# A change to a kernel

A Trainium2 kernel in raw Bass. Each change is traced through the code before it is run; then its result is given, and at the end why.

## The inputs

From the reference program:

~~~python
D_MODEL = 1024
BATCH = 1
SEQ = 256
DEPTH = 1
DEC_BATCH = 8
DEC_SEQ = 4
PAST_LEN = 2048
PAGE_SIZE = 128
LRU_WIDTH = D_MODEL
LRU_HEADS = 16
LRU_HEAD_DIM = LRU_WIDTH // LRU_HEADS
CONV_WIDTH = 4
LRU_C = 8.0
POOL_WIDTH = D_MODEL
POOL_WINDOWS = (2, 4, 8, 16)
POOL_GROUPS = len(POOL_WINDOWS)
POOL_GROUP_DIM = POOL_WIDTH // POOL_GROUPS
POOL_BUF = max(POOL_WINDOWS) - 1
N_EXPERTS = 32
TOP_K = 4
D_EXPERT = D_MODEL
SWIGLU_LIMIT = 7.0
SWIGLU_ALPHA = 1.702
PLE_DIM = 256
EPS = 1e-6
IN_COLS = LRU_WIDTH + POOL_WIDTH + 2 * D_MODEL
kernel_name = "hybrid_rglru_pool_moe_decode_step"
~~~

The reference program's inputs, by name, type and shape:

~~~text
x_prompt: float32 [1, 256, 1024]
x_sample: float32 [8, 4, 1024]
p_prompt: float32 [1, 1, 256, 256]
p_sample: float32 [1, 8, 4, 256]
state_lru_h: float32 [1, 8, 1024]
state_conv: float32 [1, 8, 3, 1024]
state_pool: float32 [1, 8, 15, 1024]
g_mix: float32 [1, 1024]
w_in: float32 [1, 1024, 4096]
conv_w: float32 [1, 4, 1024]
conv_b: float32 [1, 1024]
w_rg_a: float32 [1, 16, 64, 64]
b_rg_a: float32 [1, 1024]
w_rg_x: float32 [1, 16, 64, 64]
b_rg_x: float32 [1, 1024]
lru_lambda: float32 [1, 1024]
pool_w: float32 [1, 4, 256, 256]
pool_scale: float32 [1, 1024]
w_proj_a: float32 [1, 1024, 1024]
w_proj_b: float32 [1, 1024, 1024]
w_out: float32 [1, 1024, 1024]
g_moe: float32 [1, 1024]
w_router: float32 [1, 1024, 32]
b_router: float32 [1, 32]
w_gate_up: float32 [1, 32, 1024, 2048]
b_gate_up: float32 [1, 32, 2048]
w_down: float32 [1, 32, 1024, 1024]
b_down: float32 [1, 32, 1024]
g_ple: float32 [1, 1024]
w_ple_gate: float32 [1, 1024, 1024]
w_ple: float32 [1, 256, 1024]
g_ple_post: float32 [1, 1024]
g_final: float32 [1024]
~~~

## The kernel

This version passes the check below. Parts that the changes do not touch are left out, as marked.

~~~python
from contextlib import ExitStack
import concourse.bass as bass
from concourse import mybir
ALU = mybir.AluOpType
ACT = mybir.ActivationFunctionType
AX = mybir.AxisListType
F32 = mybir.dt.float32
BF16 = mybir.dt.bfloat16
I32 = mybir.dt.int32
U32 = mybir.dt.uint32
P = 128
D = 1024
KC = D // P
SEQ = 256
DB, DS = 8, 4
NTOK = SEQ + DB * DS
TT = 3
ROWS = [128, 128, 32]
TAIL = 48
CONV = 4
PB = 15
# ... lines 22 to 25 left out
EPS = 1e-6
NE = 32
TOPK = 4
CAP = 64
PASSES = -(-NTOK // CAP)
NCH = NE * PASSES
LIMIT, ALPHA = 7.0, 1.702
XA_W = (CONV - 1) + SEQ + DB * (CONV - 1 + DS)
XC_W = XA_W - (CONV - 1)
XB_W = PB + SEQ + DB * (PB + DS)
SLOTS = 8
FRONT = [("in", 0, 0), ("in", 2, 1), ("in", 4, 2), ("in", 1, 3), ("in", 3, 4), ("in", 5, 5),
         ("in", 6, 0), ("in", 7, 1), ("b", 0, 2), ("b", 1, 3), ("a", 0, 4), ("a", 1, 5),
         ("out", 0, 0), ("out", 1, 1)]
MOE_SLOT = [6, 7, 2, 3, 4, 5, 0, 1]
CHUNK_BANK = {"gate": 0, "hT": 0, "xT": 1, "up": 1, "x": 2, "out": 2}
# ... lines 42 to 47 stand in the diff
BIAS_PARTS = 3
BIAS_ROWS = BIAS_PARTS * NE
V_GMIX, V_CW, V_CB, V_BRA, V_BRX, V_LAM, V_PS, V_GMOE, V_GPLE = 0, 8, 40, 48, 56, 64, 72, 80, 88
NVEC = 96
def front_pieces():
    uses, turn = [0] * SLOTS, {}
    for w, j, s in FRONT:
        turn[(w, j)] = (s, uses[s])
# ... lines 56 to 66 left out
def plan_psum():
    turns, uses = {}, [0] * 8
    ring, at = [0, 1, 2, 7], [0]
    def take(name, bank=None):
        if bank is None:
            bank = ring[at[0] % 4]
            at[0] += 1
        turns[name] = (bank, uses[bank])
        uses[bank] += 1
# ... lines 76 to 81 left out
    at[0] = 1
    order = z_order()
    for n, c in enumerate(order):
# ... lines 85 to 88 left out
        if gates_behind(n) is not None:
            for i in range(4):
                take(("gate", gates_behind(n), i), 3 + i)
        if pool_behind(n) is not None:
            for e in range(2):
                take(("pool", pool_behind(n), e))
# ... lines 95 to 110 stand in the diff
        take(name, 4 + i % 4)
    return turns, uses
def plan_tail():
    names = []
    for kind in ("x2T", "pg"):
        names += [(kind, t, h) for t in range(TT) for h in range(2)]
    return {name: (n % 8, n // 8) for n, name in enumerate(names)}
def chunk_turn(kind, n):
    turn = {"gate": 0, "hT": 1, "xT": 0, "up": 1, "x": -1, "out": 2}[kind]
    return CHUNK_BANK[kind], (max(0, 2 * n + turn) if isinstance(n, int) else n * 2 + turn)
# ... lines 121 to 127 stand in the diff
                 w_gate_up, b_gate_up, w_down, b_down, g_ple, w_ple_gate, w_ple, g_ple_post, g_final,
                 y_prompt, y_sample, h_prompt, conv_prompt, pool_prompt, h_sample, conv_sample, pool_sample):
    piece_turn = front_pieces()
    turns, bank_uses = plan_psum()
    ctx = ExitStack()
    with ctx:
        def sb(name, shape, dt=F32):
            return ctx.enter_context(nc.sbuf_tensor(name, shape, dt))
        def sem(name):
            return ctx.enter_context(nc.semaphore(name))
        ps = ctx.enter_context(nc.psum_tensor("ps", [P, 8, 512], F32))
        ring = sb("ring", [P, SLOTS, KC, 512])
        x_tok = sb("x_tok", [P, TT, D])
        u_tok = sb("u_tok", [P, TT, D])
        work = sb("work", [P, 5, KC * NTOK])
        uT, ya, yb, ga, gb = (work[:, i, :].rearrange("p (c t) -> p c t", c=KC) for i in range(5))
        ident = sb("ident", [P, P])
        before = sb("before", [P, P], BF16)
        ones = sb("ones", [P, P], BF16)
        iota_cap = sb("iota_cap", [P, CAP])
# ... lines 148 to 150 left out
        def carve(n):
            carved[0] += n
            return spare[:, carved[0] - n:carved[0]]
        gate_a = carve(KC * P).rearrange("p (c w) -> p c w", c=KC)
        poolw = carve(PG * 2 * 256).rearrange("p (g k c) -> p g k c", g=PG, k=2)
        wrouter = sb("wrouter", [P, KC, NE])
# ... lines 157 to 163 stand in the diff
                                        ((0, DB * PB), (DB * PB, P), (P, HIST)))
        tail_a = sb("tail_a", [P, KC, TAIL])
# ... lines 166 to 172 stand in the diff
        logits = sb("logits", [P, TT, NE])
        top = sb("top", [P, TT, 8])
        topi = sb("topi", [P, TT, 8], U32)
        topf = sb("topf", [P, TT, 8])
        wts = sb("wts", [P, TT, 8])
        chosen = sb("chosen", [P, TT, NE])
        member = sb("member", [P, TT, NE], BF16)
# ... lines 180 to 182 left out
        slot = sb("slot", [P, TT, NCH + 1])
        passes_f = sb("passes_f", [P, 4])
        passes_i = sb("passes_i", [P, 2], I32)
# ... lines 186 to 198 left out
        square_x1 = flat_u[:, 2 * D:3 * D]
        W = KC * NTOK
# ... lines 201 to 203 left out
        hT = flat_w[:, 1536:2048].rearrange("p (c s) -> p c s", s=CAP)
        ple = flat_w[:, W:W + 3 * D].rearrange("p (t d) -> p t d", t=TT)
        state_z = flat_w[:, W:W + 2 * D].rearrange("p (i d) -> p i d", i=2)
        state_h = flat_w[:, W + 2 * D:W + 3 * D]
# ... lines 208 to 213 stand in the diff
        sel_w = flat_w[:, 3 * W + 1536:3 * W + 1920].rearrange("p (t s) -> p t s", t=TT)
        sel_wT = flat_w[:, 3 * W + 1920:3 * W + 2304].rearrange("p (t s) -> p t s", t=TT)
        wple = flat_w[:, 4 * W:4 * W + 2 * D].rearrange("p (k c) -> p k c", k=2)
        square_row = flat_w[:, 4 * W:4 * W + D]
        g_last = square_row
        g_post = flat_w[:, 4 * W + D:4 * W + 2 * D]
        sel = flat_w[:, 4 * W + 2 * D:4 * W + 2 * D + TT * CAP].rearrange("p (t s) -> p t s", s=CAP)
# ... lines 221 to 228 left out
        filled = [sem(f"psum_filled{b}") for b in range(8)]
        emptied = [sem(f"psum_emptied{b}") for b in range(8)]
# ... lines 231 to 236 left out
        small_landed = sem("small_landed")
        consts_set = sem("consts_set")
# ... lines 239 to 248 left out
        ya_ready = sem("ya_ready")
        mixed_ready = sem("mixed_ready")
        merged_ready = sem("merged_ready")
# ... lines 252 to 257 stand in the diff
        pick_gu_ready = sem("pick_gu_ready")
        pick_d_ready = sem("pick_d_ready")
        sig_ready = sem("sig_ready")
        swish_ready = sem("swish_ready")
        hidden_ready = sem("hidden_ready")
        bias_cast = sem("bias_cast")
# ... lines 264 to 281 left out
        squares = [sem(f"squares{g}") for g in range(5)]
        means = [sem(f"means{g}") for g in range(5)]
        roots = [sem(f"roots{g}") for g in range(5)]
# ... lines 285 to 289 left out
        def tok(t):
            return slice(t * P, t * P + ROWS[t])
# ... lines 292 to 294 left out
        def quarter(q):
            rows = ring[:, MOE_SLOT[q // 2], :, :].rearrange("p a b -> p (a b)").rearrange("p (k c) -> p k c", k=4)
# ... lines 297 to 302 left out
        def column_half(name):
            t, half = (name[2], name[1]) if name[0] == "out" else (name[1], name[2])
            at = ROWS[t] * half if t == TT - 1 else 0
            return slice(at, at + ROWS[t])
        def wait_filled(eng, name):
            bank, turn = turns[name]
            eng.wait_ge(filled[bank], turn + 1)
            return bank
        def wait_read(eng, name):
            bank, turn = turns[name]
            eng.wait_ge(emptied[bank], turn + 1)
# ... lines 314 to 343 left out
            def need(self, n):
                self.eng.wait_ge(self.s, n)
            def link(self, ins):
                self.need(self(ins))
        FRONT_IN = {"in": w_in[0], "a": w_proj_a[0], "b": w_proj_b[0], "out": w_out[0]}
# ... lines 349 to 442 left out
        def _(pool):
            nc.gpsimd.memset(ident[:], 0.0).then_inc(pool_step, 1)
            nc.gpsimd.memset(before[:], 1.0).then_inc(pool_step, 1)
            pool.wait_ge(pool_step, 2)
            nc.gpsimd.affine_select(out=ident[:], in_=ident[:], compare_op=ALU.not_equal, fill=1.0, base=0,
                                    pattern=[[-1, P]], channel_multiplier=1).then_inc(consts_set, 1)
            nc.gpsimd.affine_select(out=before[:], in_=before[:], compare_op=ALU.is_gt, fill=0.0, base=0,
                                    pattern=[[1, P]], channel_multiplier=-1).then_inc(consts_set, 1)
# ... lines 451 to 456 stand in the diff
            pool.wait_ge(landed[FRONT[0][2]], 16)
            for dst, src in ((raw_hist[0:DB * PB, :], state_pool[0].rearrange("b t d -> (b t) d")),
                             (raw_hist[DB * PB:P, :], state_lru_h[0]),
# ... lines 460 to 462 left out
            pool.dma_start(pool_sample[0, :, 0:PB - DS, :], state_pool[0, :, DS:PB, :]).then_inc(state_stored, 16)
            pool.wait_ge(x_cleared, 1)
            for t in range(2):
                pool.dma_start(x_tok[:, t, :], x_prompt[0, P * t:P * t + P, :]).then_inc(x_back, 16)
            pool.dma_start(x_tok[0:32, 2, :], x_sample.rearrange("b t d -> (b t) d")).then_inc(x_back, 16)
# ... lines 468 to 487 left out
            for b in range(DB):
                at = 16 + DS * b
# ... lines 490 to 507 left out
        def _(pe):
            def begin(name):
                bank, turn = turns[name]
                if turn:
                    pe.wait_ge(emptied[bank], turn)
# ... lines 513 to 523 stand in the diff
                s, turn = piece_turn[(w, j)]
                pe.wait_ge(landed[s], 16 * (turn + 1))
                return s
            def channel_block(name, s, c, rhs):
                col = (c % 4) * P
                if name == ("z", z_order()[0]):
                    b = begin(name)
                    for k in range(KC):
                        if k % 4 == 0:
                            pe.wait_ge(first_landed, 16) if k == 0 else pe.wait_ge(landed[s], 16)
                        wait_read(pe, ("uT", k))
                        mm = pe.matmul(ps[:, b, 0:NTOK], ring[:, s, k, col:col + P], rhs[:, k, :],
                                       start=(k == 0), stop=(k == KC - 1))
                    mm.then_inc(filled[b], 1)
                    return
                product(name, [(ring[:, s, k, col:col + P], rhs[:, k, :]) for k in range(KC)],
                        lambda b: ps[:, b, 0:NTOK])
            def column_products(kind, t, rows, weights):
# ... lines 542 to 558 stand in the diff
                if t == TT - 1:
                    mm.then_inc(filled[b], 1)
            for t in range(TT):
# ... lines 562 to 564 left out
                if t == 1:
                    pe.wait_ge(vec_landed[0], 16 * len(shares[0]))
                    b = begin("vec0")
                    turn_block(b, 0, raw_vec[0:V_LAM, :], V_LAM).then_inc(filled[b], 1)
# ... lines 569 to 585 left out
            seen = {0}
# ... lines 587 to 619 left out
                s = wait_piece("b", c // 4)
                channel_block(("b", c), s, c, yb)
            for c in range(KC):
# ... lines 623 to 656 stand in the diff
                    for c in range(4):
                        mm = turn_block(b, c * P, src[:, 4 * h + c, :], P, TAIL)
                    mm.then_inc(filled[b], 1)
            def turn_tails():
# ... lines 661 to 664 left out
                for t in range(TT):
                    b = begin(("pT", t))
                    for k in range(2):
                        mm = turn_block(b, k * P, p_tok[0:ROWS[t], t, k * P:k * P + P], ROWS[t])
                    mm.then_inc(filled[b], 1)
            def embed():
                for t in range(TT):
                    wait_read(pe, ("pT", t))
# ... lines 673 to 697 stand in the diff
                for j, block in enumerate(blocks):
                    mm = pe.transpose(ps[:, b, j * P:j * P + P], block, ident[:])
                mm.then_inc(filled[b], 1)
# ... lines 701 to 710 left out
            def weigh_gate_up(Q, i):
                for k in range(KC):
                    q = k // 2
                    if k % 2 == 0:
                        s, turn = place(Q, i, q)
# ... lines 716 to 727 left out
            def weigh_down(Q, i):
                b = CHUNK_BANK["out"]
                for j in range(2):
                    q = GU_PIECES + j
                    s, turn = place(Q, i, q)
                    pe.wait_ge(piece_landed[s], turn * 16 + 16)
                    for k in range(4):
                        at = D * k
# ... lines 736 to 752 left out
            def quad(Q, begins):
                for i in range(4):
# ... lines 755 to 771 left out
                    if i % 2 == 1:
                        pe.wait_ge(sel_w_ready, m + 1)
                        pe.wait_ge(emptied[B_S], m * 2 + bank_uses[B_S])
                        for t in range(TT):
                            mm = pe.transpose(ps[:, B_S, t * P:t * P + P], sel_w[:, t, :], ident[:])
                        mm.then_inc(filled[B_S], 1)
                    pe.wait_ge(pick_d_ready, n + 1)
# ... lines 779 to 793 stand in the diff
                        quad(c * QUADS + q4, False)
            add_pair(passes * PAIRS)
            def begin_tail(name):
                bank, turn = tail_turns[name]
                if turn:
                    pe.wait_ge(t_emptied[bank], turn)
                return bank
            for bank in B_Y:
                pe.wait_ge(emptied[bank], sums_before(bank, passes * PAIRS) + 1)
# ... lines 803 to 830 left out
        def _(act):
            step = Chain(act, act_step)
            load_vectors(act, 0)
            def square_sums(g, t, src, scratch):
                nc.scalar.activation(scratch[0:ROWS[t], :], src, ACT.Square,
                                     accum_out=stat[0:ROWS[t], g, 0, t:t + 1]).then_inc(squares[g], 1)
# ... lines 837 to 892 left out
            def lru_out(p):
                act.wait_ge(h_scanned, p + 1)
                for i in range(2):
                    nc.scalar.copy(ya[:, 2 * p + i, 0:SEQ], xc[:, i, 0:SEQ])
                    last = nc.scalar.copy(ya[:, 2 * p + i, SEQ:NTOK].rearrange("p (b t) -> p b t", b=DB),
# ... lines 898 to 931 left out
            act.wait_ge(bias_landed, 16 * 2 * BIAS_PARTS)
            wait_filled(act, ("b", KC - 1))
            for i in range(BIAS_PARTS):
                rows = BIAS_ROWS - NE * i
# ... lines 936 to 951 stand in the diff
            def embedded(t, h):
                b = wait_filled(act, ("ple", t, h))
                nc.scalar.copy(ple[0:ROWS[t], t, 512 * h:512 * h + 512], ps[column_half(("ple", t, h)), b, :]) \
                    .then_inc(emptied[b], 1)
            def copy_inputs(n):
                b = chunk_filled(act, "x", n)
                nc.scalar.copy(x_rows, ps[:, b, :]).then_inc(emptied[b], 1)
            def keep_tails():
# ... lines 960 to 962 left out
                for i in (2, 0, 1):
                    for h in range(2):
# ... lines 965 to 967 left out
                        nc.scalar.copy(dst, ps[0:TAIL, b, :]).then_inc(emptied[b], 1)
                for t in range(TT):
                    b = wait_filled(act, ("pT", t))
                    nc.scalar.copy(pT[:, :, tok(t)],
                                   ps[:, b, 0:2 * P].rearrange("p (k t) -> p k t", k=2)[:, :, 0:ROWS[t]]) \
                        .then_inc(emptied[b], 1)
            def keep_embedding():
                act.wait_ge(state_stored, 16 * (4 + 3 * DB))
# ... lines 976 to 982 stand in the diff
                for t in range(TT):
                    for h in range(2):
                        wait_read(act, ("ple", t, h))
                    if t:
                        act.wait_ge(squares[2], t)
                    square_sums(2, t, ple[0:ROWS[t], t, :], square_row)
                act.wait_ge(means[2], 1)
                nc.scalar.activation(stat[:, 2, 2, :], stat[:, 2, 1, :], ACT.Sqrt).then_inc(roots[2], 1)
            def quad(Q, begins):
                for i in range(4):
# ... lines 993 to 1002 left out
                    if i % 2 == 1:
                        act.wait_ge(filled[B_S], m * 2 + (bank_uses[B_S] + 1))
                        nc.scalar.copy(sel_wT.rearrange("p t s -> p (t s)"), ps[:, B_S, 0:TT * P]) \
                            .then_inc(emptied[B_S], 1)
                    b = chunk_filled(act, "out", n)
                    rows = o_pair[CAP * (i % 2):CAP * (i % 2) + CAP, :]
                    nc.scalar.copy(rows[:, 0:512], ps[0:CAP, b, :])
# ... lines 1010 to 1019 stand in the diff
                        quad(c * QUADS + q4, False)
            for t in range(TT):
                for h in range(2):
                    bank = pair_bank(t, h)
                    act.wait_ge(emptied[bank], sums_before(bank, passes * PAIRS) + 1)
                if t:
                    act.wait_ge(squares[3], t)
                square_sums(3, t, x2[0:ROWS[t], t, :], square_tail)
            act.wait_ge(means[3], 1)
            nc.scalar.activation(stat[:, 3, 2, :], stat[:, 3, 1, :], ACT.Sqrt).then_inc(roots[3], 1)
            act.wait_ge(x2_squared, 1)
            for t in range(TT):
                R = ROWS[t]
# ... lines 1033 to 1047 left out
        def _(dve):
# ... lines 1049 to 1056 left out
            def mean(g, rows, cols):
                V.tensor_scalar(stat[0:rows, g, 1, cols], stat[0:rows, g, 0, cols], 1.0 / D, EPS,
                                ALU.mult, ALU.add).then_inc(means[g], 1)
            dve.wait_ge(x_landed[1], 16)
            step.link(V.tensor_tensor(u_tok[:, 1, :], x_tok[:, 1, :], x_tok[:, 1, :], ALU.mult))
            step.link(V.tensor_reduce(stat[:, 0, 0, 1:2], u_tok[:, 1, :], AX.X, ALU.add))
            dve.wait_ge(squares[0], TT - 1)
            mean(0, P, slice(0, TT))
            b = wait_filled(dve, "vec0")
# ... lines 1066 to 1072 stand in the diff
                b = wait_filled(dve, ("uT", c))
                V.scalar_tensor_tensor(out=uT[:, c, :], in0=ps[:, b, 0:NTOK], scalar=vec[:, V_GMIX + c:V_GMIX + c + 1],
                                       in1=rstd_row, op0=ALU.mult, op1=ALU.mult).then_inc(emptied[b], 1)
            V.memset(xb[:, :, 0:PB], 0.0).then_inc(pads_set, 1)
            b = wait_filled(dve, "vec1")
            V.tensor_copy(vec[:, V_LAM:NVEC], ps[:, b, V_LAM:NVEC]).then_inc(emptied[b], 1)
            wait_read(dve, "vec1")
            for i in range(BIAS_PARTS):
                rows = slice(NE * i, NE * i + NE)
# ... lines 1082 to 1128 left out
            def pooling(g):
# ... lines 1130 to 1146 left out
                for i in range(2):
                    own = [prompt_samples(t[:, i, :], PB)[1][:, :, PB:] for t in (src, xb)]
                    last = V.scalar_tensor_tensor(out=mixed[:, i, SEQ:].rearrange("p (b t) -> p b t", b=DB),
# ... lines 1150 to 1152 left out
            def lru(p):
# ... lines 1154 to 1169 left out
                for i in range(2):
                    last = V.tensor_tensor_scan(out=xc[:, i, :], data0=a_[:, i, :], data1=i_[:, i, :], initial=0.0,
                                                op0=ALU.mult, op1=ALU.add)
                last.then_inc(h_scanned, 1)
            for p in range(4):
# ... lines 1175 to 1180 stand in the diff
                b = wait_filled(dve, ("b", c))
                wait_read(dve, ("z", 24 + c))
                V.tensor_tensor(gb[:, c, :], gb[:, c, :], ps[:, b, 0:NTOK], ALU.mult).then_inc(emptied[b], 1)
            for c in range(KC):
                b = wait_filled(dve, ("a", c))
                wait_read(dve, ("z", 16 + c))
                V.tensor_tensor(ga[:, c, :], ga[:, c, :], ps[:, b, 0:NTOK], ALU.mult).then_inc(emptied[b], 1)
                wait_read(dve, ("a", c))
                V.tensor_tensor(ga[:, c, :], ga[:, c, :], gb[:, c, :], ALU.add).then_inc(merged_ready, 1)
                if c in (1, 3):
                    i = (c + 1) // 2
                    rows = BIAS_ROWS - NE * i
                    dve.wait_ge(bias_cast, i)
# ... lines 1194 to 1196 left out
            def turned(dst, bank, t, at):
                return V.tensor_tensor(dst, ps[:, bank, :].rearrange("p (c t) -> p c t", c=4)[:, :, 0:ROWS[t]],
                                       vec[:, at:at + 4].unsqueeze(2).to_broadcast([P, 4, ROWS[t]]), ALU.mult)
            def inverse_root(g, t):
                R = ROWS[t]
                dve.wait_ge(squares[g], t + 1)
# ... lines 1203 to 1271 stand in the diff
            wait_read(dve, "rank")
            for c in range(1, PASSES):
                step(V.tensor_scalar(slot[:, :, c * NE:c * NE + NE], slot[:, :, 0:NE], float(-CAP * c), None,
                                            ALU.add))
# ... lines 1276 to 1278 left out
            V.tensor_copy(passes_i[0:1, 0:2], passes_f[0:1, 1:3]).then_inc(passes_ready, 1)
# ... lines 1280 to 1296 left out
            def add_pair(m):
                for t in range(TT):
                    for h in range(2):
                        bank = pair_bank(t, h)
                        dve.wait_ge(filled[bank], sums_before(bank, m) + 1)
                        x_half = x2[0:ROWS[t], t, 512 * h:512 * h + 512]
                        ins = V.tensor_tensor(x_half, x_half, ps[column_half(("y", t, h)), bank, :], ALU.add)
                        if t < TT - 1 or h == 1:
                            ins.then_inc(emptied[bank], 1)
            def scale_embedding():
# ... lines 1307 to 1309 left out
                for t in range(TT):
                    R = ROWS[t]
# ... lines 1312 to 1314 left out
            def quad(Q, e0, begins):
                for i in range(4):
                    n, m, e = Q * 4 + i, Q * 2 + i // 2, e0 + i
                    bank, turn = chunk_turn("out", n)
                    dve.wait_ge(filled[bank], turn + (bank_uses[bank] - 1))
                    select(n + 1)
                    pick_expert(pick_d[:], e).then_inc(pick_d_ready, 1)
# ... lines 1322 to 1328 stand in the diff
                    if begins and i == 2:
                        dve.wait_ge(squares[2], TT)
                        mean(2, P, slice(0, TT))
# ... lines 1332 to 1335 left out
                    V.tensor_scalar(gate, ps[:, b, :], LIMIT, None, ALU.min).then_inc(emptied[b], 1)
                    dve.wait_ge(sig_ready, n + 1)
                    V.tensor_tensor(gate, gate, sg, ALU.mult).then_inc(swish_ready, 1)
                    b = chunk_filled(dve, "up", n)
                    V.tensor_scalar(up, ps[:, b, :], LIMIT, -LIMIT, ALU.min, ALU.max).then_inc(emptied[b], 1)
# ... lines 1341 to 1345 left out
                    if i % 2 == 0 and not (begins and i == 0):
                        add_pair(m)
                    b = chunk_filled(dve, "hT", n)
# ... lines 1349 to 1358 stand in the diff
                        quad(c * QUADS + q4, q4 * 4, False)
            add_pair(passes * PAIRS)
            for t in range(TT):
                for h in range(2):
                    b = wait_tail_filled(dve, ("x2T", t, h))
                    turned(x2T[:, 4 * h:4 * h + 4, tok(t)], b, t, V_GPLE + 4 * h).then_inc(t_emptied[b], 1)
            dve.wait_ge(squares[3], TT)
            mean(3, P, slice(0, TT))
            dve.wait_ge(roots[3], 1)
            V.reciprocal(stat[:, 3, 3, :], stat[:, 3, 2, :]).then_inc(x2_squared, 1)
            dve.wait_ge(g_last_landed, 16)
            for t in range(TT):
                R = ROWS[t]
                for h in range(2):
                    wait_tail_read(dve, ("pg", t, h))
                    s = sig[0:R, h, :]
                    x_half = x2[0:R, t, 512 * h:512 * h + 512]
                    step.link(V.tensor_tensor(s, s, ple[0:R, t, 512 * h:512 * h + 512], ALU.mult))
                    ins = V.tensor_tensor(x_half, x_half, s, ALU.add)
# ... lines 1378 to 1405 left out
~~~

## The check

Each version is built for the chip and then run in the instruction-level simulator with its race detector on. The run must end, and the outputs must be finite and agree with the reference within bounds. A version can fail by a data race, a semaphore race, a deadlock, NaN or inf, wrong values, a read of memory that it has not written, or a refusal by the build. The simulator fills memory that was never written with NaN and refuses most reads of bytes that still belong to an earlier tile. The race detector takes semaphore waits and drains, with what follows from them, as order. Queue order serves between TensorE's matmuls and transposes, except in the row-tile case below; on another engine it does not order a compute instruction's write after an earlier compute instruction's read, whatever the distance. It also counts as data races, when nothing orders them, two engines on one PSUM bank and 32-partition quadrant, reads included; two matmuls from different row tiles of one tiling mode into one bank and quadrant; and two Pool instructions in which different Q7 cores both read or both write the same 16 partitions, the cores being counted from each operand's start partition. A wait on an engine's compute instruction covers its earlier compute instructions. Most reads of SBUF or PSUM bytes last written under another tensor's name are refused, padding included.

## Change 1, to the kernel above

~~~diff
--- before.py
+++ after.py
@@ -42,6 +42,7 @@
 B_S, B_Y = 3, [4, 5, 6, 7, 3]
 PAIRS = NE // 2
 QUADS = NE // 4
+TILES = [2, 0, 1]
 GATE_LOADS, SMALL_LOADS = 4, 3
 GU_PIECES, PIECES = KC // 2, KC // 2 + 2
 QUAD_PIECES = 4 * PIECES
@@ -95,16 +96,12 @@
     for w in ("b", "a"):
         for c in range(KC):
             take((w, c))
-    for t in range(TT):
-        for half in range(2):
-            take(("out", half, t))
-        for h in range(2):
-            if t:
-                take(("xT", t - 1, h))
-    take("logits")
-    for h in range(2):
-        take(("xT", TT - 1, h))
-    take("rank")
+    for name in [("out", 0, 2), ("out", 1, 2), ("out", 0, 0), ("xT", 2, 0), ("xT", 2, 1), ("out", 1, 0),
+                 ("out", 0, 1), ("xT", 0, 0), ("xT", 0, 1), ("out", 1, 1), ("xT", 1, 0), ("xT", 1, 1)]:
+        take(name)
+    take("logits", 3)
+    take("rank_ahead", 4)
+    take("rank", 5)
     late = [("state", i, h) for i in (2, 0, 1) for h in range(2)] + [("pT", t) for t in range(TT)] \
         + [("ple", t, h) for t in range(TT) for h in range(2)]
     for i, name in enumerate(late):
@@ -121,7 +118,7 @@
 def last_product(w, j):
     if w == "in":
         return ("z", [c for c in z_order() if c // 4 == j][-1])
-    return ("out", j, TT - 1) if w == "out" else (w, 4 * j + 3)
+    return ("out", j, TILES[-1]) if w == "out" else (w, 4 * j + 3)
 def hybrid_layer(nc, x_prompt, x_sample, p_prompt, p_sample, state_lru_h, state_conv, state_pool,
                  g_mix, w_in, conv_w, conv_b, w_rg_a, b_rg_a, w_rg_x, b_rg_x, lru_lambda,
                  pool_w, pool_scale, w_proj_a, w_proj_b, w_out, g_moe, w_router, b_router,
@@ -157,7 +154,7 @@
         brouter = sb("brouter", [P, NE])
         vec = sb("vec", [P, NVEC])
         gain_pairs = sb("gain_pairs", [P, KC])
-        lam = sb("lam", [P, 12, KC])
+        lam = carve(12 * KC).rearrange("p (i c) -> p i c", i=12)
         expert_col = sb("expert_col", [P, NE + 1], BF16)
         hist = carve(KC * HIST).rearrange("p (c w) -> p c w", c=KC)
         hist_pool, hist_h, hist_conv = (hist[:, :, a:b] for a, b in
@@ -166,7 +163,7 @@
         tail_b = sb("tail_b", [P, KC, TAIL])
         xa = carve(4 * XA_W).rearrange("p (b w) -> p b w", b=2)
         mixed = carve(2 * NTOK).rearrange("p (k t) -> p k t", k=2)
-        inv_count = sb("inv_count", [P, PB])
+        inv_count = carve(PB)
         stat = sb("stat", [P, 5, 4, TT])
         root_spare = sb("root_spare", [P, TT])
         sig_spare = sb("sig_spare", [P, TT])
@@ -208,6 +205,8 @@
         onehot = flat_w[:, 2 * W:2 * W + 384].rearrange("p (t k e) -> p t k e", t=TT, k=TOPK)
         weighted = flat_w[:, 2 * W + 384:2 * W + 768].rearrange("p (t k e) -> p t k e", t=TT, k=TOPK)
         below = sb("below", [P, PASSES])
+        iota_slot = sb("iota_slot", [P, CAP])
+        half_sums = stat[:, 4, 3, 0:2]
         bias_parts = flat_w[:, W + 3 * D:W + 3 * D + 3 * D // 2].bitcast(BF16)
         x_rows = flat_w[:, 3 * W:3 * W + 512]
         o_pair = flat_w[:, 3 * W + 512:3 * W + 512 + D]
@@ -252,6 +251,9 @@
         x_back = sem("x_back")
         state_stored = sem("state_stored")
         top_ready = sem("top_ready")
+        logits_ready = sem("logits_ready")
+        router_scaled = sem("router_scaled")
+        sel_ahead = sem("sel_ahead")
         member_ready = sem("member_ready")
         passes_ready = sem("passes_ready")
         sel_ready = sem("sel_ready")
@@ -451,6 +453,8 @@
             nc.gpsimd.memset(ones[:], 1.0).then_inc(consts_set, 1)
             nc.gpsimd.iota(iota_cap[:], pattern=[[1, CAP]], base=0, channel_multiplier=0,
                            allow_small_or_imprecise_dtypes=True).then_inc(consts_set, 1)
+            nc.gpsimd.iota(iota_slot[:], pattern=[[1, CAP]], base=1, channel_multiplier=0,
+                           allow_small_or_imprecise_dtypes=True).then_inc(consts_set, 1)
             nc.gpsimd.iota(iota_pass[:], pattern=[[CAP, PASSES]], base=0, channel_multiplier=0,
                            allow_small_or_imprecise_dtypes=True).then_inc(consts_set, 1)
             load_vectors(pool, 1)
@@ -513,11 +517,9 @@
                 return bank
             def turn_block(bank, col, src, rows, width=P):
                 return pe.transpose(ps[0:width, bank, col:col + rows], src, ident[0:rows, 0:rows])
-            def product(name, pairs, out, ready=None):
+            def product(name, pairs, out):
                 b = begin(name)
                 for k, (lhs, rhs) in enumerate(pairs):
-                    if ready is not None:
-                        pe.wait_ge(ready, k + 1)
                     mm = pe.matmul(out(b), lhs, rhs, start=(k == 0), stop=(k == len(pairs) - 1))
                 mm.then_inc(filled[b], 1)
             def wait_piece(w, j):
@@ -542,17 +544,18 @@
                 names = [("out", h, t) if kind == "out" else (kind, t, h) for h in range(2)]
                 if t < TT - 1:
                     for name, w in zip(names, weights):
-                        product(name, list(zip(rows, w)), lambda b: ps[0:ROWS[t], b, :],
-                                merged_ready if name == ("out", 0, 0) else None)
+                        product(name, list(zip(rows, w)), lambda b: ps[0:ROWS[t], b, :])
                     return
                 banks = [begin(name) for name in names]
                 for k, row in enumerate(rows):
+                    if kind == "out":
+                        pe.wait_ge(merged_ready, k + 1)
                     for name, w, b in zip(names, weights, banks):
                         mm = pe.matmul(ps[column_half(name), b, :], row, w[k], start=(k == 0),
                                        stop=(k == len(rows) - 1))
                         if k == len(rows) - 1:
                             mm.then_inc(filled[b], 1)
-            pe.wait_ge(consts_set, 5)
+            pe.wait_ge(consts_set, 6)
             def turn_input(c, t):
                 b = turns[("uT", c)][0]
                 mm = turn_block(b, t * P, x_tok[0:ROWS[t], t, c * P:c * P + P], ROWS[t])
@@ -623,34 +626,78 @@
                 s = wait_piece("a", c // 4)
                 channel_block(("a", c), s, c, ya)
             slots = [wait_piece("out", half) for half in range(2)]
-            def turn_residual(t):
-                for h in range(2):
-                    wait_read(pe, ("out", h, t))
-                for h in range(2):
-                    b = begin(("xT", t, h))
-                    for c in range(4):
-                        mm = turn_block(b, c * P, x_tok[0:ROWS[t], t, (4 * h + c) * P:(4 * h + c) * P + P], ROWS[t])
+            out_rows = [[ga[:, k, tok(t)] for k in range(KC)] for t in range(TT)]
+            out_weights = [[ring[:, slots[half], k, :] for k in range(KC)] for half in range(2)]
+            def turn_residual(t, h):
+                wait_read(pe, ("out", h, t))
+                b = begin(("xT", t, h))
+                for c in range(4):
+                    mm = turn_block(b, c * P, x_tok[0:ROWS[t], t, (4 * h + c) * P:(4 * h + c) * P + P], ROWS[t])
+                mm.then_inc(filled[b], 1)
+            logits_bank = begin("logits")
+            def router_logits(t):
+                M = min(ROWS[t], 64)
+                for k in range(KC):
+                    if k % 4 == 0:
+                        wait_read(pe, ("xT", t, k // 4))
+                    for r in range(0, ROWS[t], M):
+                        mm = pe.matmul(ps[r:r + M, logits_bank, t * NE:t * NE + NE],
+                                       uT[:, k, t * P + r:t * P + r + M],
+                                       wrouter[:, k, :], start=(k == 0), stop=(k == KC - 1))
+                mm.then_inc(logits_ready, 1)
+            def out_block(half, t, ks, b):
+                for k in ks:
+                    mm = pe.matmul(ps[0:ROWS[t], b, :], out_rows[t][k], out_weights[half][k],
+                                   start=(k == 0), stop=(k == KC - 1))
+                if KC - 1 in ks:
                     mm.then_inc(filled[b], 1)
-            def router_logits(t):
-                for h in range(2):
-                    wait_read(pe, ("xT", t, h))
-                M = min(ROWS[t], 64)
-                for r in range(0, ROWS[t], M):
-                    for k in range(KC):
-                        mm = pe.matmul(ps[r:r + M, b, t * NE:t * NE + NE], uT[:, k, t * P + r:t * P + r + M],
-                                       wrouter[:, k, :], start=(k == 0), stop=(k == KC - 1))
+            def out_half(half, t):
+                out_block(half, t, range(KC), begin(("out", half, t)))
+            column_products("out", 2, out_rows[2], out_weights)
+            out_half(0, 0)
+            turn_residual(2, 0)
+            turn_residual(2, 1)
+            out_half(1, 0)
+            pe.wait_ge(router_scaled, 1)
+            router_logits(2)
+            out_half(0, 1)
+            turn_residual(0, 0)
+            turn_residual(0, 1)
+            b = begin(("out", 1, 1))
+            out_block(1, 1, range(4), b)
+            router_logits(0)
+            out_block(1, 1, range(4, KC), b)
+            def tile_ranks(b, t, seen):
+                for q in seen:
+                    pe.matmul(ps[:, b, t * NE:t * NE + NE], ones[:], member[:, q, :], start=(q == seen[0]), stop=False)
+                return pe.matmul(ps[:, b, t * NE:t * NE + NE], before[:], member[:, t, :],
+                                 start=not seen, stop=True)
+            pe.wait_ge(member_ready, 2)
+            b = begin("rank_ahead")
+            tile_ranks(b, 2, [])
+            tile_ranks(b, 0, [2]).then_inc(filled[b], 1)
+            turn_residual(1, 0)
+            turn_residual(1, 1)
+            router_logits(1)
+            def gather_tile(b, t):
+                for g in range(2):
+                    mm = pe.matmul(ps[64 * g:64 * g + 64, b, :], sel[:, t, :], x_tok[:, t, 512 * g:512 * g + 512],
+                                   start=(t == TILES[0]), stop=(t == TILES[-1]))
                 return mm
+            pe.wait_ge(sel_ahead, 1)
+            inputs_bank, turn = chunk_turn("x", 0)
+            pe.wait_ge(emptied[inputs_bank], turn + bank_uses[inputs_bank])
+            for t in TILES[:2]:
+                gather_tile(inputs_bank, t)
+            pe.wait_ge(member_ready, 3)
+            b = begin("rank")
+            tile_ranks(b, 1, [2, 0])
             for t in range(TT):
-                column_products("out", t, [ga[:, k, tok(t)] for k in range(KC)],
-                                [[ring[:, slots[half], k, :] for k in range(KC)] for half in range(2)])
-                if t:
-                    turn_residual(t - 1)
-            b = begin("logits")
-            router_logits(0)
-            turn_residual(TT - 1)
-            for t in range(1, TT):
-                mm = router_logits(t)
+                mm = pe.matmul(ps[:, b, TT * NE:TT * NE + NE], ones[:], member[:, t, :],
+                               start=(t == 0), stop=(t == TT - 1))
             mm.then_inc(filled[b], 1)
+            pe.wait_ge(sel_ready, 1)
+            gather_tile(inputs_bank, 1).then_inc(filled[inputs_bank], 1)
             def turn_state(i, src):
                 for h in range(2):
                     b = begin(("state", i, h))
@@ -673,25 +720,13 @@
                 for t in range(TT):
                     column_products("ple", t, [pT[:, k, tok(t)] for k in range(2)],
                                     [[wple[:, k, 512 * h:512 * h + 512] for k in range(2)] for h in range(2)])
-            pe.wait_ge(member_ready, 1)
-            b = begin("rank")
-            for t in range(TT):
-                for q in range(t + 1):
-                    mm = pe.matmul(ps[:, b, t * NE:t * NE + NE], (before if q == t else ones)[:], member[:, q, :],
-                                   start=(q == 0), stop=(q == t))
-            for t in range(TT):
-                mm = pe.matmul(ps[:, b, TT * NE:TT * NE + NE], ones[:], member[:, t, :],
-                               start=(t == 0), stop=(t == TT - 1))
-            mm.then_inc(filled[b], 1)
             def half(g):
                 return slice(g * CAP, g * CAP + CAP)
             def gather(n):
                 pe.wait_ge(sel_ready, n + 1)
                 b = begin_chunk(pe, "x", n)
-                for t in range(TT):
-                    for g in range(2):
-                        mm = pe.matmul(ps[half(g), b, :], sel[:, t, :], x_tok[:, t, 512 * g:512 * g + 512],
-                                       start=(t == 0), stop=(t == TT - 1))
+                for t in TILES:
+                    mm = gather_tile(b, t)
                 mm.then_inc(filled[b], 1)
             def turn_rows(kind, n, blocks):
                 b = begin_chunk(pe, kind, n)
@@ -779,15 +814,14 @@
                     begin_sums("out", n, pick_d[:], 2 * D)
                     chunk_read(pe, "hT", n)
                     weigh_down(Q, i)
-            gather(0)
             chunk_read(pe, "x", 0)
             turn_rows("xT", 0, x_blocks)
             pe.wait_ge(bias_cast, BIAS_PARTS)
             quad(0, True)
+            pe.wait_ge(passes_ready, 1)
+            passes = pe.value_load(passes_i[0:1, 0:1], min_val=1, max_val=PASSES)
             with pe.Fori(1, QUADS) as Q:
                 quad(Q, False)
-            pe.wait_ge(passes_ready, 1)
-            passes = pe.value_load(passes_i[0:1, 0:1], min_val=1, max_val=PASSES)
             with pe.If(passes > 1):
                 with pe.Fori(1, passes) as c:
                     with pe.Fori(0, QUADS) as q4:
@@ -936,16 +970,36 @@
                 if i:
                     act.wait_ge(bias_rest, i)
                 nc.scalar.copy(bias_parts[0:rows, :], bias[0:rows, :]).then_inc(bias_cast, 1)
-            for t in range(TT):
+            def root_of(t, at):
+                act.wait_ge(means[1], at + 1)
+                nc.scalar.activation(stat[0:ROWS[t], 1, 2, t:t + 1], stat[0:ROWS[t], 1, 1, t:t + 1], ACT.Sqrt) \
+                    .then_inc(roots[1], 1)
+            def keep_channels(t, h):
+                b = wait_filled(act, ("xT", t, h))
+                nc.scalar.copy(uT[:, 4 * h:4 * h + 4, tok(t)],
+                               ps[:, b, :].rearrange("p (c t) -> p c t", c=4)[:, :, 0:ROWS[t]]) \
+                    .then_inc(emptied[b], 1)
+            act.wait_ge(bias_cast, BIAS_PARTS)
+            for at, t in enumerate(TILES[:2]):
                 for half in range(2):
                     wait_read(act, ("out", half, t))
-                act.wait_ge(squares[1], t) if t else act.wait_ge(bias_cast, BIAS_PARTS)
+                if at:
+                    act.wait_ge(squares[1], at)
                 square_sums(1, t, x_tok[0:ROWS[t], t, :], square_x1)
-                act.wait_ge(means[1], t + 1)
-                nc.scalar.activation(stat[0:ROWS[t], 1, 2, t:t + 1], stat[0:ROWS[t], 1, 1, t:t + 1], ACT.Sqrt) \
-                    .then_inc(roots[1], 1)
-            for t in range(TT):
-                act.wait_ge(top_ready, t + 1)
+                root_of(t, at)
+                for h in range(2):
+                    keep_channels(t, h)
+            def half_squares(h):
+                wait_read(act, ("out", h, 1))
+                act.wait_ge(squares[1], 2 + h)
+                nc.scalar.activation(square_x1[:, 512 * h:512 * h + 512], x_tok[:, 1, 512 * h:512 * h + 512],
+                                     ACT.Square, accum_out=half_sums[:, h:h + 1]).then_inc(squares[1], 1)
+            half_squares(0)
+            keep_channels(1, 0)
+            half_squares(1)
+            root_of(1, 2)
+            for at, t in enumerate(TILES):
+                act.wait_ge(top_ready, at + 1)
                 nc.scalar.activation(wts[0:ROWS[t], t, 0:TOPK], top[0:ROWS[t], t, 0:TOPK], ACT.Exp,
                                      bias=wts[0:ROWS[t], t, 6:7],
                                      accum_out=wts[0:ROWS[t], t, 4:5]).then_inc(wts_raw, 1)
@@ -976,7 +1030,7 @@
                 for t in range(TT):
                     for h in range(2):
                         embedded(t, h)
-                act.wait_ge(squares[1], TT)
+                act.wait_ge(squares[1], TT + 1)
                 for t in range(TT):
                     nc.scalar.copy(x2[0:ROWS[t], t, :], x_tok[0:ROWS[t], t, :]).then_inc(x1_copied, 1)
             def embedding_squares():
@@ -1010,10 +1064,10 @@
                     nc.scalar.copy(rows[:, 512:1024], ps[CAP:2 * CAP, b, :]).then_inc(emptied[b], 1)
             copy_inputs(0)
             quad(0, True)
+            act.wait_ge(passes_ready, 1)
+            passes = act.value_load(passes_i[0:1, 0:1], min_val=1, max_val=PASSES)
             with act.Fori(1, QUADS) as Q:
                 quad(Q, False)
-            act.wait_ge(passes_ready, 1)
-            passes = act.value_load(passes_i[0:1, 0:1], min_val=1, max_val=PASSES)
             with act.If(passes > 1):
                 with act.Fori(1, passes) as c:
                     with act.Fori(0, QUADS) as q4:
@@ -1066,7 +1120,7 @@
             V.tensor_copy(vec[:, 0:V_LAM], ps[:, b, 0:V_LAM]).then_inc(emptied[b], 1)
             dve.wait_ge(roots[0], 1)
             V.reciprocal(stat[:, 0, 3, :], stat[:, 0, 2, :]).then_inc(rstd_ready, 1)
-            dve.wait_ge(consts_set, 5)
+            dve.wait_ge(consts_set, 6)
             wait_read(dve, "vec0")
             wait_read(dve, "rstd")
             for c in range(KC):
@@ -1175,6 +1229,9 @@
                 conv(p)
                 pooling(p)
                 lru(p)
+            dve.wait_ge(small_landed, 16 * SMALL_LOADS)
+            V.tensor_tensor(wrouter[:], wrouter[:], vec[:, V_GMOE:V_GMOE + KC].unsqueeze(2).to_broadcast([P, KC, NE]),
+                            ALU.mult).then_inc(router_scaled, 1)
             dve.wait_ge(mixed_ready, PG)
             V.memset(x_tok[:, TT - 1, :], 0.0).then_inc(x_cleared, 1)
             for c in range(KC):
@@ -1203,69 +1260,85 @@
                 mean(g, R, slice(t, t + 1))
                 dve.wait_ge(roots[g], t + 1)
                 return V.reciprocal(stat[0:R, g, 3, t:t + 1], stat[0:R, g, 2, t:t + 1])
-            def add_out(t):
-                for half in range(2):
-                    b = wait_filled(dve, ("out", half, t))
-                    x_half = x_tok[0:ROWS[t], t, 512 * half:512 * half + 512]
-                    V.tensor_tensor(x_half, x_half, ps[column_half(("out", half, t)), b, :], ALU.add) \
-                        .then_inc(emptied[b], 1)
-            def channels_of(t):
-                for h in range(2):
-                    b = wait_filled(dve, ("xT", t, h))
-                    turned(uT[:, 4 * h:4 * h + 4, tok(t)], b, t, V_GMOE + 4 * h).then_inc(emptied[b], 1)
-            add_out(0)
-            add_out(1)
-            channels_of(0)
-            step(inverse_root(1, 0))
-            add_out(2)
-            channels_of(1)
-            step(inverse_root(1, 1))
-            channels_of(2)
-            step(inverse_root(1, 2))
-            b = wait_filled(dve, "logits")
-            step.need(step.n)
-            for t in range(TT):
+            def add_out(half, t):
+                b = wait_filled(dve, ("out", half, t))
+                x_half = x_tok[0:ROWS[t], t, 512 * half:512 * half + 512]
+                V.tensor_tensor(x_half, x_half, ps[column_half(("out", half, t)), b, :], ALU.add) \
+                    .then_inc(emptied[b], 1)
+            def factor_of(t, at):
+                dve.wait_ge(roots[1], at + 1)
+                step.link(V.reciprocal(stat[0:ROWS[t], 1, 3, t:t + 1], stat[0:ROWS[t], 1, 2, t:t + 1]))
+            def mean_of(t, at):
+                dve.wait_ge(squares[1], at + 1)
+                mean(1, ROWS[t], slice(t, t + 1))
+            def choose(t, at):
                 R = ROWS[t]
-                last = V.scalar_tensor_tensor(out=logits[0:R, t, :], in0=ps[0:R, b, t * NE:t * NE + NE],
-                                              scalar=stat[0:R, 1, 3, t:t + 1], in1=brouter[0:R, :],
-                                              op0=ALU.mult, op1=ALU.add)
-            last.then_inc(emptied[b], 1)
-            wait_read(dve, "logits")
-            for t in range(TT):
-                last = step(V.max(top[0:ROWS[t], t, :], logits[0:ROWS[t], t, :]))
-            step.need(last)
-            for t in range(TT):
-                last = step(V.max_index(topi[0:ROWS[t], t, :], top[0:ROWS[t], t, :], logits[0:ROWS[t], t, :]))
-            for t in range(TT):
-                V.tensor_scalar(wts[0:ROWS[t], t, 6:7], top[0:ROWS[t], t, 0:1], -1.0, None, ALU.mult) \
-                    .then_inc(top_ready, 1)
-            step.need(last)
-            for t in range(TT):
-                last = step(V.tensor_copy(topf[0:ROWS[t], t, :], topi[0:ROWS[t], t, :]))
-            step.need(last)
-            step.link(V.tensor_tensor(onehot, iota_cap[:, 0:NE].unsqueeze(1).unsqueeze(1)
-                                      .to_broadcast([P, TT, TOPK, NE]),
-                                      topf[:, :, 0:TOPK].unsqueeze(3).to_broadcast([P, TT, TOPK, NE]), ALU.is_equal))
-            step.link(V.tensor_reduce(chosen[:], onehot.rearrange("p t k e -> p t e k"), AX.X, ALU.add))
-            V.tensor_copy(member[:], chosen[:]).then_inc(member_ready, 1)
-            step.link(V.memset(slot[:, :, NCH:NCH + 1], -1.0))
-            b = wait_filled(dve, "rank")
-            dve.wait_ge(member_ready, 1)
-            step.link(V.scalar_tensor_tensor(out=slot[:, :, 0:NE],
-                                        in0=ps[:, b, 0:TT * NE].rearrange("p (t e) -> p t e", t=TT), scalar=1.0,
-                                        in1=chosen[:], op0=ALU.add, op1=ALU.mult))
-            step.link(V.tensor_scalar(slot[:, :, 0:NE], slot[:, :, 0:NE], -1.0, None, ALU.add))
+                b = turns["logits"][0]
+                dve.wait_ge(logits_ready, at + 1)
+                ins = V.scalar_tensor_tensor(out=logits[0:R, t, :], in0=ps[0:R, b, t * NE:t * NE + NE],
+                                             scalar=stat[0:R, 1, 3, t:t + 1], in1=brouter[0:R, :],
+                                             op0=ALU.mult, op1=ALU.add)
+                if at == TT - 1:
+                    ins.then_inc(emptied[b], 1)
+                    wait_read(dve, "logits")
+                else:
+                    step.link(ins)
+                step.link(V.max(top[0:R, t, :], logits[0:R, t, :]))
+                step.link(V.max_index(topi[0:R, t, :], top[0:R, t, :], logits[0:R, t, :]))
+                step.link(V.tensor_copy(topf[0:R, t, :], topi[0:R, t, :]))
+                step.link(V.tensor_tensor(onehot[:, t, :, :], iota_cap[:, 0:NE].unsqueeze(1).to_broadcast([P, TOPK, NE]),
+                                          topf[:, t, 0:TOPK].unsqueeze(2).to_broadcast([P, TOPK, NE]), ALU.is_equal))
+                step.link(V.tensor_reduce(chosen[:, t, :], onehot[:, t, :, :].rearrange("p k e -> p e k"), AX.X,
+                                          ALU.add))
+                V.tensor_copy(member[:, t, :], chosen[:, t, :]).then_inc(member_ready, 1)
+                V.tensor_scalar(wts[0:R, t, 6:7], top[0:R, t, 0:1], -1.0, None, ALU.mult).then_inc(top_ready, 1)
             def column(buf, t, n):
                 return buf[:, t, n:n + 1] if isinstance(n, int) else buf[:, t, bass.ds(n, 1)]
+            def select_tile(t, n):
+                return V.tensor_scalar(sel[:, t, :], iota_slot[:], column(slot, t, n),
+                                       stat[:, 1, 3, t:t + 1], ALU.is_equal, ALU.mult)
             def select(n):
                 for t in range(TT):
-                    last = V.tensor_scalar(sel[:, t, :], iota_cap[:], column(slot, t, n),
-                                           stat[:, 1, 3, t:t + 1], ALU.is_equal, ALU.mult)
+                    last = select_tile(t, n)
                 last.then_inc(sel_ready, 1)
+            def slots_of(name, tiles):
+                b = wait_filled(dve, name)
+                return V.scalar_tensor_tensor(out=slot[:, tiles, 0:NE],
+                                              in0=ps[:, b, 0:TT * NE].rearrange("p (t e) -> p t e", t=TT)[:, tiles, :],
+                                              scalar=1.0, in1=chosen[:, tiles, :], op0=ALU.add, op1=ALU.mult)
+            add_out(0, 2)
+            add_out(1, 2)
+            mean_of(2, 0)
+            factor_of(2, 0)
+            add_out(0, 0)
+            add_out(1, 0)
+            choose(2, 0)
+            mean_of(0, 1)
+            factor_of(0, 1)
+            add_out(0, 1)
+            choose(0, 1)
+            dve.wait_ge(squares[1], 3)
+            step.link(V.tensor_scalar(half_sums[:, 0:1], half_sums[:, 0:1], 1.0 / D, EPS, ALU.mult, ALU.add))
+            add_out(1, 1)
+            slots_of("rank_ahead", slice(0, TT, 2)).then_inc(emptied[turns["rank_ahead"][0]], 1)
+            b = wait_filled(dve, ("xT", 1, 1))
+            V.tensor_copy(uT[:, 4:8, tok(1)], ps[:, b, :].rearrange("p (c t) -> p c t", c=4)).then_inc(emptied[b], 1)
+            wait_read(dve, "rank_ahead")
+            select_tile(2, 0)
+            select_tile(0, 0).then_inc(sel_ahead, 1)
+            dve.wait_ge(squares[1], 4)
+            V.tensor_scalar(stat[:, 1, 1, 1:2], half_sums[:, 1:2], 1.0 / D, half_sums[:, 0:1], ALU.mult, ALU.add) \
+                .then_inc(means[1], 1)
+            factor_of(1, 2)
+            choose(1, 2)
+            dve.wait_ge(member_ready, TT)
+            step.link(slots_of("rank", slice(1, 2)))
+            select_tile(1, 0).then_inc(sel_ready, 1)
+            step.link(V.memset(slot[:, :, NCH:NCH + 1], 0.0))
             def pick_expert(dst, e):
                 col = expert_col[0:BIAS_ROWS, bass.ds(e, 1)] if not isinstance(e, int) else expert_col[0:BIAS_ROWS, e:e + 1]
                 return V.tensor_copy(dst[0:BIAS_ROWS, :], col.to_broadcast([BIAS_ROWS, CAP]))
-            select(0)
+            b = turns["rank"][0]
             pick_expert(pick_gu, 0).then_inc(pick_gu_ready, 1)
             V.tensor_reduce(passes_f[0:1, 0:1], ps[0:1, b, TT * NE:TT * NE + NE], AX.X, ALU.max) \
                 .then_inc(emptied[b], 1)
@@ -1322,7 +1395,7 @@
                     if i % 2 == 0:
                         for q in range(2):
                             for t in range(TT):
-                                last = V.tensor_scalar(sel_w[:, t, CAP * q:CAP * q + CAP], iota_cap[:],
+                                last = V.tensor_scalar(sel_w[:, t, CAP * q:CAP * q + CAP], iota_slot[:],
                                                        column(slot, t, n + q), column(comb, t, e + q),
                                                        ALU.is_equal, ALU.mult)
                         last.then_inc(sel_w_ready, 1)
@@ -1349,10 +1422,10 @@
                     V.tensor_copy(in_halves(hT), by_channel(b)).then_inc(emptied[b], 1)
                     gathered(n + 1)
             quad(0, 0, True)
+            dve.wait_ge(passes_ready, 1)
+            passes = dve.value_load(passes_i[0:1, 0:1], min_val=1, max_val=PASSES)
             with dve.Fori(1, QUADS) as Q:
                 quad(Q, Q * 4, False)
-            dve.wait_ge(passes_ready, 1)
-            passes = dve.value_load(passes_i[0:1, 0:1], min_val=1, max_val=PASSES)
             with dve.If(passes > 1):
                 with dve.Fori(1, passes) as c:
                     with dve.Fori(0, QUADS) as q4:
~~~

### Trace

1. Hunks in order.
 - Adds `TILES = [2, 0, 1]`.
 - `plan_psum`: twelve out/xT names on ring banks 0, 1, 2, 7; `take("logits", 3)`, `take("rank_ahead", 4)`, `take("rank", 5)`.
 - `last_product` for `out` uses tile 1.
 - `lam`, `inv_count` move into `carve`; `iota_slot` (256 bytes per partition) and `half_sums` are added.
 - Semaphores `logits_ready`, `router_scaled`, `sel_ahead`; a sixth `consts_set` increment from Pool.
 - PE: out, residual transposes, router, ranks and first gather are interleaved; `value_load` moves before the quad loop.
 - ACT: per-tile squares, `keep_channels`, `half_squares`; `squares[1]` ends at 4.
 - DVE: `wrouter` scaled in place, `choose`, `slots_of`, `select_tile`; slots count from 1, `sel_w` uses `iota_slot`.

2. Ring order. With ring positions counted from the first name: o02:0, o12:1, o00:2, x20:3, x21:0, o10:1, o01:2, x00:3, x01:0, o11:1, x10:2, x11:3. PE begins them in exactly this order: `column_products("out", 2, ...)`, `out_half(0, 0)`, both `turn_residual(2, ·)`, `out_half(1, 0)`, `out_half(0, 1)`, `turn_residual(0, ·)`, `begin(("out", 1, 1))`, `turn_residual(1, ·)`. Turn numbers and begins agree.

3. Does the three-engine interleave stall before the experts?
 - DVE empties o02 and o12; ACT squares tile 2 (`squares[1]`=1), DVE `mean_of(2, 0)` (`means[1]`=1), ACT root (`roots[1]`=1), DVE `factor_of(2, 0)`.
 - DVE empties o00, o10; ACT keeps x20, x21; PE `router_logits(2)` gives `logits_ready`=1; `choose(2, 0)` runs.
 - ACT squares tile 0 (2), DVE `means[1]`=2, ACT keeps x00, x01, PE `router_logits(0)` gives 2, DVE `choose(0, 1)` raises `member_ready` to 2.
 - ACT `half_squares(0)` needs out(0,1) read and `squares[1]`≥2, giving 3; DVE then empties o11; PE ranks, x10, x11; ACT `half_squares(1)` gives 4; DVE raises `means[1]` to 3, ACT roots to 3.
 - PE `router_logits(1)` gives 3, `choose(1, 2)` gives `member_ready`=3, rank follows, then `sel_ready`=1. No cycle up to here.

4. Is bank 3 touched by PE and DVE at once? `router_logits(0)` waits on `wait_read(pe, ("xT", 0, 0))`; ACT empties that after `means[1]`≥2, which DVE raises after the linked read in `choose(2, 0)`. `router_logits(1)` follows `pe.wait_ge(member_ready, 2)`, raised after the linked read in `choose(0, 1)`. Ordered both times.

5. Accumulation flags. The Trainium skill's PSUM page says a `first_mm` matmul clears bits, not data, over the bank and the written quadrants. In `router_logits` r=0 and r=64 occupy different quadrants and each tile's group closes before the next opens. `tile_ranks(b, 1, [2, 0])` starts on q=2 only and ends on `before`. `tile_ranks(b, 2, [])` starts on its only matmul. The split `out_block(1, 1, ...)` owns its bank. Sound.

6. Slot arithmetic. An unchosen token gets (rank+1)·0 = 0 and `iota_slot` starts at 1, so no match; chosen rank r gives r+1. Pass 1 subtracts 64, so r=64 becomes 1 and r=63 becomes 0. The sentinel column becomes 0.0. Both `select_tile` and `sel_w` use `iota_slot`. Values agree with the old numbering. Tile order 2, 0, 1 only permutes slots.

7. New operands. `wrouter` scaling waits for `small_landed` and follows `wait_read(dve, "vec1")`. `half_sums` columns 0 and 1 are separate words, ordered by `squares[1]` 3 and 4. `sel` lies in the last channel of `gb`; DVE's wait on out filled implies PE saw `merged_ready` 8, so the earlier reads are done. `uT` is rewritten by ACT only after out products, which follow the z products on PE. The size of `spare` and the loads over it are in lines left out, so the carve is not judged.

8. `consts_set`: two `affine_select`, ones, and three iotas give 6; PE and DVE wait for 6. Closed.

9. Semaphore totals on each newly assigned bank, since the later phase waits on `bank_uses`. Bank 4: `rank_ahead` increments `filled[4]` once, through `tile_ranks(b, 0, [2]).then_inc(filled[b], 1)`, and `emptied[4]` once. Bank 5: rank increments `filled[5]` at the last count matmul, and `emptied[5]` at the `passes_f` reduce. Bank 2: the chunk gather increments `filled[inputs_bank]` once.

 Bank 3: `take("logits", 3)` adds one use. `choose` gives `ins.then_inc(emptied[b], 1)` on its last tile, so `emptied[3]` stays in step. What raises `filled[3]`? The last matmul of every `router_logits` does `mm.then_inc(logits_ready, 1)`. The old code ended the logits with `mm.then_inc(filled[b], 1)`; that block is removed. `begin` does not increment. No printed line fills bank 3 for logits.

10. Does anyone depend on it? Let U = `bank_uses[3]` including logits. Before the experts, `filled[3]` = U−1 and `emptied[3]` = U. In the first quad at i=1, m=0, PE does `pe.wait_ge(emptied[B_S], m * 2 + bank_uses[B_S])`, which is U: satisfied. It transposes `sel_w` and `mm.then_inc(filled[B_S], 1)` brings `filled[3]` to U. ACT does `act.wait_ge(filled[B_S], m * 2 + (bank_uses[B_S] + 1))`, which is U+1, and waits.

 Could the old count carry a spare increment? In the passing code the same expression must guard the copy of those transposes; a spare increment would have let ACT read `B_S` beside the PE write. So the old count was exact and the new one is one short.

11. Can another fill of bank 3 release ACT? The next candidate is the pair sum for the last tile, with bank `B_Y[4]` = 3. It multiplies by `sel_wT`, which ACT has not copied, and the bank must be emptied first by that ACT copy. ACT issues in order, so its out copies at i=1 never follow either. PE and DVE then starve on `emptied` and `filled` of the chunk banks. Nothing else raises `filled[3]`.

12. Forecast. Steps 2 to 8 show no earlier race or wrong value on printed lines. The missing `filled[3]` increment is certain on every schedule and is met in the first quad: ACT waits for U+1 with the count at U, so the run hangs.

Verdict before the run: it deadlocks (chance of passing: 4 in 100).

### Result

The version deadlocked.

~~~text
DeadlockException: Deadlock detected!
simulate(): machine quiescent with 9 timeline(s) still parked — deadlock:
  Core 0: ACT waits for PE, PE waits for ACT.
  The program has branches, so an instruction said to be still to come may never run.
  Core 0: ACT is stuck at I-3484 (TensorCopy, kernel.py:1059): psum_filled3 (Sem111) is 6 and must be >= 7. PE I-1803 (Matmult, kernel.py:784) would add 1, but comes 6 instructions after I-1792, where PE is stuck; 10 more instructions would add to it.
  Core 0: PE is stuck at I-1792 (EventSemaphore, just before kernel.py:784): psum_emptied2 (Sem118) is 22 and must be >= 23. ACT I-3487 (TensorCopy, kernel.py:1064) would add 1, but comes 2 instructions after I-3484, where ACT is stuck; 20 more instructions would add to it.
  Core 0: PL is stuck at I-730 (DMACopy, kernel.py:505): squares2 (Sem209) is 0 and must be >= 3. ACT I-3490 (Activation, kernel.py:869) would add 1, but comes 4 instructions after I-3484, where ACT is stuck; 2 more instructions would add to it.
  Core 0: DVE is stuck at I-4335 (TensorScalarPtr, kernel.py:1112): squares2 (Sem209) is 0 and must be >= 3. ACT I-3490 (Activation, kernel.py:869) would add 1, but comes 4 instructions after I-3484, where ACT is stuck; 2 more instructions would add to it.
  Core 0: SP is stuck at I-5208 (FusedRegOps, just
~~~

## Trying a fix

Steps 9 and 10 found this fault. ACT's line names psum_filled3 at 6, needing 7: five earlier fills plus the sel_w transposes, against the U of 6 that counts logits. The emptied2 and squares2 waits only follow from ACT. Logits must fill its bank once, on tile 1.

~~~diff
--- before.py
+++ after.py
@@ -645,5 +645,5 @@
                                        uT[:, k, t * P + r:t * P + r + M],
                                        wrouter[:, k, :], start=(k == 0), stop=(k == KC - 1))
-                mm.then_inc(logits_ready, 1)
+                mm.then_inc(filled[logits_bank] if t == TILES[-1] else logits_ready, 1)
             def out_block(half, t, ks, b):
                 for k in ks:
@@ -1275,5 +1275,8 @@
                 R = ROWS[t]
                 b = turns["logits"][0]
-                dve.wait_ge(logits_ready, at + 1)
+                if at == TT - 1:
+                    wait_filled(dve, "logits")
+                else:
+                    dve.wait_ge(logits_ready, at + 1)
                 ins = V.scalar_tensor_tensor(out=logits[0:R, t, :], in0=ps[0:R, b, t * NE:t * NE + NE],
                                              scalar=stat[0:R, 1, 3, t:t + 1], in1=brouter[0:R, :],
~~~

The last router matmul now raises filled[3] to 6, DVE's last choose waits for exactly that, and the later transposes bring 7, so ACT goes on. Each matmul keeps a single increment, and nothing printed waits for logits_ready 3. Bank 3 then has six fills and six empties before the experts. The remaining risk is a fault behind the first: an alias of the carved spare, or an ordering in the loops or the tail that the hang never reached. Chance of passing: 79 in 100.

The patched version passed the check.

The run confirms the repaired count: ACT passes its bank 3 wait, and the quads, the loops and the tail end with right values under the check. The patched version was not run on a chip. The patch cures the fault and gives up nothing: the last matmul still carries one increment and DVE still waits for that matmul. The hunk that moves `lam` and `inv_count` into `carve` was tested only together with the rest.

## Why change 1 failed

The rule comes from `plan_psum`: each use booked with `take` must raise that bank's `filled` and `emptied` once, because later waits are computed from `bank_uses`. Before the change the logits block ended in `mm.then_inc(filled[b], 1)`, which kept the two in step. A chip would hang too: between engines the semaphore waits are the order, and the Trainium skill's page on hangs lists unsatisfiable waits as a cause.

The trace in hindsight. The forecast was right, and for the real cause. Steps 9 and 10 decided it, and both hold. Step 11 is confirmed in substance: PE is parked ahead of its next fill of bank 3.

One sentence of step 11 is false for DVE: it does not starve on `filled` of a chunk bank but parks on `squares2`, at `dve.wait_ge(squares[2], TT)`, which ACT would raise.

Step 10's claim that the old count was exact rested on inference, since other users of bank 3 are partly in left-out lines; the result bears it out. Step 7 left the carve open; the patched version, which differs from the failing one only in the two repaired places, settles that for the check.

To carry over. When a PSUM product moves to a semaphore of its own but is still booked in the bank's use count, check that each booked use still raises both that bank's filled and emptied semaphores once, because later waits are computed from the booked count.
